# A change to a kernel

A Trainium2 kernel in raw Bass. Each change is traced through the code before it is run; then its result is given, and at the end why.

## The inputs

From the reference program:

~~~python
D_MODEL = 1024
BATCH = 1
SEQ = 128
DEPTH = 1
DEC_BATCH = 1
DEC_SEQ = 512
PAST_LEN = 128
GRID_W = 64
Q_BLOCK = 128
RMS_EPS = 1e-6
ROPE_THETA = 10000.0
N_MOD = 6
H_A = 8
KV_A = 2
HD_A = 128
H_B = 8
Q_LORA = 256
KV_LORA = 128
NOPE_B = 128
ROPE_B = 64
VD_B = 128
N_EXPERTS = 64
TOP_K = 8
N_GROUPS = 8
TOPK_GROUPS = 4
D_EXPERT = 256
D_SHARED = 256
ROUTED_SCALE = 2.5
EXPERT_BLOCK = 128
IN_SIZES = (H_A * HD_A, KV_A * HD_A, KV_A * HD_A, Q_LORA, KV_LORA, ROPE_B, D_MODEL, D_MODEL)
D_IN = H_A * HD_A + 2 * KV_A * HD_A + Q_LORA + KV_LORA + ROPE_B + 2 * D_MODEL
kernel_name = 'hybrid_gqa_mla_moe_diffusion_step'
~~~

The reference program's inputs, by name, type and shape:

~~~text
x_prompt: float32 [1, 128, 1024]
x_sample: float32 [1, 512, 1024]
c: float32 [1, 1024]
cache_gqa_k: float32 [1, 1, 2, 128, 128]
cache_gqa_v: float32 [1, 1, 2, 128, 128]
cache_mla_ckv: float32 [1, 1, 128, 128]
cache_mla_krope: float32 [1, 1, 128, 64]
c_ctx: float32 [1024]
w_mod: float32 [1, 1024, 6144]
b_mod: float32 [1, 6144]
norm1_g: float32 [1, 1024]
norm2_g: float32 [1, 1024]
w_in: float32 [1, 1024, 4032]
gqa_qn: float32 [1, 128]
gqa_kn: float32 [1, 128]
mla_qa_g: float32 [1, 256]
mla_kva_g: float32 [1, 128]
w_qb: float32 [1, 256, 1536]
w_kvb: float32 [1, 128, 2048]
mla_qn_nope: float32 [1, 128]
mla_qn_rope: float32 [1, 64]
mla_kn_nope: float32 [1, 128]
mla_kn_rope: float32 [1, 64]
w_oa: float32 [1, 1024, 1024]
w_ob: float32 [1, 1024, 1024]
w_out: float32 [1, 1024, 1024]
w_router: float32 [1, 1024, 64]
router_bias: float32 [1, 64]
w_e1: float32 [1, 64, 1024, 256]
w_e3: float32 [1, 64, 1024, 256]
w_e2: float32 [1, 64, 256, 1024]
w_s1: float32 [1, 1024, 256]
w_s3: float32 [1, 1024, 256]
w_s2: float32 [1, 256, 1024]
~~~

## The kernel

This version passes the check below. Parts that the changes do not touch are left out, as marked.

~~~python
from contextlib import ExitStack
import numpy as np
# ... lines 3 to 8 stand in the diff
AX_X = mybir.AxisListType.X
P = 128
D = 1024
SEQ, LAT, PAST = 128, 512, 128
TOK = SEQ + LAT
NT = TOK // P
KT = D // P
GRID_W = 64
EPS = 1e-6
THETA = 10000.0
N_MOD = 6
HA, KVA, HD = 8, 2, 128
HB, QL, KVL, NOPE, ROPE, VD = 8, 256, 128, 128, 64, 128
KEYS = TOK + PAST
NK = KEYS // P
NE, TOPK, NG, TOPG = 64, 8, 8, 4
FE = 256
ROUTED_SCALE = 2.5
BIG = 1e30
OVF = TOK * TOPK // P
NBLK = NE + OVF
RING = 4
C_QA, C_KA, C_VA = 0, 1024, 1280
C_CQ, C_CKV, C_KR = 1536, 1792, 1920
C_GA, C_GB = 1984, 3008
ZN = C_GA - C_KA
Z_K, Z_V, Z_CQ, Z_CKV, Z_KR = 0, 256, 512, 768, 896
def key_col(t):
    return 0 if t == 0 else P * (t + 1)
class Mem:
    def __init__(self, tensor):
        self.t = tensor
    def at(self, off, *shape, rows=P):
        n = int(np.prod(shape))
        v = self.t[0:rows, off:off + n]
        if len(shape) == 2:
            v = v.rearrange("p (a b) -> p a b", a=shape[0])
        if len(shape) == 3:
            v = v.rearrange("p (a b c) -> p a b c", a=shape[0], b=shape[1])
        return v
def program(nc, I, O, S):
    ctx = ExitStack()
    with ctx:
        build(nc, I, O, S, ctx)
def build(nc, I, O, S, ctx):
    def sb(name, shape, dt=F32):
        return ctx.enter_context(nc.sbuf_tensor(name, shape, dt))
    def sem(name):
# ... lines 57 to 62 stand in the diff
    oB = mem.at(M_OB, HB, TOK)
    ident = sb("ident", [P, P])
    cols = sb("cols", [P, 84])
    modc = sb("modc", [P, 16, 2])
    small = sb("small", [P, 128])
    nhalf = sb("nhalf", [P, 16])
    psum = ctx.enter_context(nc.psum_tensor("psum", [P, 4096], F32))
    def bank(b, n=1):
        return psum[:, b * 512:(b + n) * 512]
    CqA = mem.at(M_TB, NT, HD)
    SqA = mem.at(M_TB + 640, NT, HD)
    CkA = mem.at(M_TB + 1280, NT, HD)
    SkA = mem.at(M_TB + 1920, NT, HD)
    CqB = mem.at(M_TB + 2560, NT, ROPE)
    SqB = mem.at(M_TB + 2880, NT, ROPE)
    CkB = mem.at(M_TB + 3200, NT, ROPE)
    SkB = mem.at(M_TB + 3520, NT, ROPE)
    kTA = mem.at(M_TB + 3840, KVA, KEYS)
    vA = mem.at(M_TB + 5376, NK, KVA, HD)
    krT = mem.at(M_TB + 6912, KEYS, rows=ROPE)
    cqT = mem.at(M_TB + 7680, 2, TOK)
    ckvT = mem.at(M_TB + 8960, KEYS)
# ... lines 85 to 111 left out
    rows = mem.at(M_SC + 5120, 128, rows=84)
    xt = mem.at(M_SC, NT, D)
    sqd = mem.at(M_SC + 5248, D)
    gA = mem.at(M_R + 6144 + 7680, 4, HD)
    gB = mem.at(M_R + 6144 + 7680 + 512, 4, ROPE)
    wmod = [mem.at(M_OA + 4096 * b, KT, 512) for b in range(4)]
    wz = mem.at(M_R + 6144, KT, ZN)
    w_mod_v = I["w_mod"][0].rearrange("(k p) n -> p k n", p=P)
    w_in_v = I["w_in"][0].rearrange("(k p) n -> p k n", p=P)
    pm = bank(7)[:, 0:32].rearrange("p (c y) -> p c y", y=2)
    modr = mem.at(M_SC + 6272, 4, 512, rows=2)
    class Chain:
        def __init__(self, eng, s, n=0):
            self.eng, self.s, self.n = eng, s, n
        def __call__(self, ins):
            self.n = self.n + 1
            ins.then_inc(self.s, 1)
            self.eng.wait_ge(self.s, self.n)
    with nc.Block() as block:
        @block.sync
        def _(sp):
            sp.dma_start(rows[0:8, :], I["c_ctx"].rearrange("(k p) -> k p", p=P)).then_inc(s_rows, 16)
            sp.dma_start(rows[8:16, :], I["c"].rearrange("a (k p) -> (a k) p", p=P)).then_inc(s_rows, 16)
            sp.dma_start(rows[16:64, :], I["b_mod"].rearrange("a (k p) -> (a k) p", p=P)).then_inc(s_rows, 16)
            sp.dma_start(rows[64:72, :], I["norm1_g"].rearrange("a (k p) -> (a k) p", p=P)).then_inc(s_rows, 16)
            sp.dma_start(rows[72:80, :], I["norm2_g"].rearrange("a (k p) -> (a k) p", p=P)).then_inc(s_rows, 16)
            sp.dma_start(rows[80:82, :], I["mla_qa_g"].rearrange("a (k p) -> (a k) p", p=P)).then_inc(s_rows, 16)
            sp.dma_start(rows[82:83, :], I["mla_qn_nope"]).then_inc(s_rows, 16)
            sp.dma_start(rows[83:84, :], I["mla_kn_nope"]).then_inc(s_rows, 16)
# ... lines 141 to 149 left out
            for n, (dst, src, w) in enumerate((
# ... lines 151 to 153 left out
                sp.dma_start(dst[:, 0, :], src.to_broadcast([P, w])).then_inc(s_gain, 16)
                sp.dma_start(dst[:, 1, 0:h], src[:, h:w].to_broadcast([P, h])).then_inc(s_gain, 16)
                sp.dma_start(dst[:, 1, h:w], src[:, 0:h].to_broadcast([P, h])).then_inc(s_gain, 16)
            for dst, src in ((CqA, I["cos_a"]), (SqA, I["sin_a"]), (CqB, I["cos_b"]), (SqB, I["sin_b"])):
                sp.dma_start(dst, src.rearrange("(t p) w -> p t w", p=P)).then_inc(s_tabs, 16)
            sp.dma_start(wz, w_in_v[:, :, C_KA:C_GA]).then_inc(s_wz, 16)
        @block.gpsimd
        def _(pool):
            pool.memset(nhalf[:, :], -0.5).then_inc(s_p, 1)
            pool.memset(invlen[:, 0:2], 1.0 / HD).then_inc(s_p, 1)
            pool.memset(invlen[:, 2:3], 1.0 / QL).then_inc(s_p, 1)
            pool.memset(invlen[:, 3:4], 1.0 / KVL).then_inc(s_p, 1)
            pool.memset(invlen[:, 4:5], 1.0 / ROPE).then_inc(s_p, 1)
            pool.wait_ge(s_sqx, NT)
            pool.wait_ge(s_p, 5)
            pool.tensor_scalar(ss, ss, 1.0 / D, EPS, ALU.mult, ALU.add).then_inc(s_p, 1)
            pool.wait_ge(s_p, 6)
            pool.tensor_tensor(rstd, ss, nhalf[:, 0:NT], ALU.pow).then_inc(s_rstd, 1)
        @block.scalar
        def _(act):
            act.wait_ge(s_rows, 16 * 8)
            act.activation(rows[0:16, :], rows[0:16, :], ACT.Silu).then_inc(s_silu, 1)
            for t in range(NT):
                act.wait_ge(s_x[t], 16)
                if t:
                    act.wait_ge(s_sqx, t)
                act.activation(sqd, xt[:, t, :], ACT.Square, accum_out=ss[:, t:t + 1]).then_inc(s_sqx, 1)
            for c in range(4):
                act.wait_ge(s_mod1, c + 1)
                act.activation(modr[:, c, :], bank(c)[0:2, :], ACT.Copy).then_inc(s_modr, 1)
            act.wait_ge(s_A1, 3)
            for t in range(NT):
                y = min(t, 1)
                act.wait_ge(s_xT, t + 1)
                for k in range(4, 8):
                    ins = act.activation(hT[:, k, t * P:(t + 1) * P],
                                         bank(2 * (t % 2) + 1)[:, (k - 4) * P:(k - 3) * P], ACT.Identity,
                                         bias=modc[:, k, y:y + 1], scale=A1[:, k, y:y + 1])
                ins.then_inc(s_xeA, 1)
        @block.vector
        def _(dve):
# ... lines 195 to 212 left out
            for t in range(NT):
                y = min(t, 1)
                dve.wait_ge(s_xT, t + 1)
                for k in range(4):
                    ins = dve.tensor_scalar(hT[:, k, t * P:(t + 1) * P],
                                            bank(2 * (t % 2))[:, k * P:(k + 1) * P],
                                            A1[:, k, y:y + 1], modc[:, k, y:y + 1], ALU.mult, ALU.add)
                ins.then_inc(s_xeV, 1)
        @block.tensor
        def _(pe):
            pe.wait_ge(s_const, 16)
            pe.wait_ge(s_silu, 1)
            pe.transpose(bank(6)[:, 0:84], rows[0:84, :], ident[0:84, 0:84]).then_inc(s_rowsT, 1)
            pe.wait_ge(s_cols, 1)
            for c in range(4):
                for k in range(KT):
                    if k % (KT // 2) == 0:
                        pe.wait_ge(s_wm[2 * c + min(k, 1)], 16)
                    mm = pe.matmul(bank(c)[0:2, :], cols[:, k:k + 9:8], wmod[c][:, k, :],
                                   start=(k == 0), stop=(k == KT - 1))
                mm.then_inc(s_mod1, 1)
# ... lines 234 to 243 left out
                for k in range(KT):
                    tr = pe.transpose(bank(2 * (t % 2), 2)[:, k * P:(k + 1) * P],
                                      xt[:, t, k * P:(k + 1) * P], ident[:, :])
                tr.then_inc(s_xT, 1)
    zs = [mem.at(M_SC + 960 * b, ZN) for b in range(2)]
    zq = [mem.at(M_SC + 1920 + 960 * b, ZN) for b in range(2)]
    zn = [mem.at(M_SC + 3840 + 960 * b, ZN) for b in range(2)]
    rot = mem.at(M_SC + 5760, 256)
    kgB = mem.at(M_SC + 6016, KVL)
# ... lines 253 to 258 stand in the diff
    s_z = sem("s_z")
    s_zs = sem("s_zs")
    s_zq = sem("s_zq")
    s_zm = sem("s_zm")
    s_zr = sem("s_zr")
    s_zn = sem("s_zn")
    s_zT = sem("s_zT")
    s_zeV, s_zeA = sem("s_zeV"), sem("s_zeA")
    s_cache = sem("s_cache")
# ... lines 268 to 273 left out
    def project_gqa(pe, h, t):
        for k in range(KT):
            mm = pe.matmul(pZ[:, t * P:(t + 1) * P], hT[:, k, t * P:(t + 1) * P],
                           wq[:, k, bass.ds(h * HD, HD)], start=(k == 0), stop=(k == KT - 1))
        return mm
    def project_mla(pe, h, t):
        w = NOPE + ROPE
        for k in range(2):
            pe.matmul(pZ[:, t * P:(t + 1) * P], cqT[:, k, t * P:(t + 1) * P],
                      wqb[:, k, bass.ds(h * w, NOPE)], start=(k == 0), stop=(k == 1))
        for k in range(2):
            mm = pe.matmul(pZ[:, 640 + t * ROPE:640 + (t + 1) * ROPE], cqT[:, k, t * P:(t + 1) * P],
                           wqb[:, k, bass.ds(h * w + NOPE, ROPE)], start=(k == 0), stop=(k == 1))
        return mm
    with nc.Block() as block:
        @block.sync
        def _(sp):
            for g in range(KVA):
                sp.dma_start(cache[:, g * HD:(g + 1) * HD], I["cache_gqa_k"][0, 0, g]).then_inc(s_cache, 16)
                sp.dma_start(vA[:, 1, g, :], I["cache_gqa_v"][0, 0, g]).then_inc(s_vc, 16)
            sp.dma_start(cache[:, 256:384], I["cache_mla_ckv"][0, 0]).then_inc(s_cache, 16)
            sp.dma_start(cache[:, 384:448], I["cache_mla_krope"][0, 0]).then_inc(s_cache, 16)
            sp.dma_start(kgB, I["mla_kva_g"].to_broadcast([P, KVL])).then_inc(s_cache, 16)
            sp.dma_start(wq, w_in_v[:, :, C_QA:C_KA]).then_inc(s_wq, 16)
            sp.dma_start(wkvb, I["w_kvb"][0]).then_inc(s_wkvb, 16)
            sp.wait_ge(s_zn, 1)
            for g in range(KVA):
                sp.dma_start(O["gk"][0, 0, g], zn[0][:, Z_K + g * HD:Z_K + (g + 1) * HD]).then_inc(s_out, 16)
                sp.dma_start(O["gv"][0, 0, g], vA[:, 0, g, :]).then_inc(s_out, 16)
            sp.dma_start(O["ckv"][0, 0], zn[0][:, Z_CKV:Z_CKV + KVL]).then_inc(s_out, 16)
            sp.dma_start(O["kr"][0, 0], zn[0][:, Z_KR:Z_KR + ROPE]).then_inc(s_out, 16)
            sp.wait_ge(s_out, 16 * 6)
        @block.tensor
        def _(pe):
            pe.wait_ge(s_wz, 16)
            def project(t):
# ... lines 310 to 312 left out
                for c0, c1, bb in ((0, 512, b), (512, ZN, b + 1)):
                    for k in range(KT):
                        mm = pe.matmul(bank(bb)[:, 0:c1 - c0], hT[:, k, t * P:(t + 1) * P], wz[:, k, c0:c1],
                                       start=(k == 0), stop=(k == KT - 1))
                mm.then_inc(s_z, 1)
            def turn(t):
                if t < NT:
                    pe.wait_ge(s_zn, t + 1)
                    src = [zn[t % 2][:, o:o + w] for o, w in ((0, P), (P, P), (Z_CQ, P), (Z_CQ + P, P),
                                                              (Z_CKV, P), (Z_KR, ROPE))]
                    at = [0, 1, 2, 3, 4, 5]
                else:
                    pe.wait_ge(s_cache, 16 * 5)
                    src = [cache[:, o:o + w] for o, w in ((0, P), (P, P), (256, P), (384, ROPE))]
# ... lines 327 to 330 left out
                for a, s in zip(at, src):
# ... lines 332 to 345 left out
        def _(act):
            def take(t):
# ... lines 348 to 350 left out
                act.activation(zs[t % 2], psum[:, 1024 * (t % 2):1024 * (t % 2) + ZN], ACT.Copy).then_inc(s_zs, 1)
                act.wait_ge(s_zs, t + 1)
                act.activation(vA[:, key_col(t) // P, :, :].rearrange("p g d -> p (g d)"),
                               zs[t % 2][:, Z_V:Z_V + 256], ACT.Copy)
                act.activation(zq[t % 2], zs[t % 2], ACT.Square).then_inc(s_zq, 1)
            def untangle(t):
                act.wait_ge(s_zT, t + 1)
                c = key_col(t) if t < NT else P
                act.activation(ckvT[:, c:c + P], bank(5)[:, 0:P], ACT.Copy)
                act.activation(krT[:, c:c + P], bank(5)[0:ROPE, P:2 * P], ACT.Copy).then_inc(s_zeA, 1)
# ... lines 361 to 368 left out
        def _(pool):
            for t in range(NT):
                pool.wait_ge(s_zm, t + 1)
                pool.tensor_scalar(ss, ss, EPS, None, ALU.add).then_inc(s_p2, 1)
                pool.wait_ge(s_p2, t + 1)
                pool.tensor_tensor(rstd, ss, nhalf[:, 0:5], ALU.pow).then_inc(s_zr, 1)
        @block.vector
        def _(dve):
# ... lines 377 to 381 left out
            for q, k, raw, g, w, scale in ((CqA, CkA, CqA, gA, HD, SCALE_A), (SqA, SkA, SqA, gA, HD, SCALE_A),
                                           (CqB, CkB, CqB, gB, ROPE, SCALE_B), (SqB, SkB, SqB, gB, ROPE, SCALE_B)):
                swapped = int(raw is SqA or raw is SqB)
                chain(dve.tensor_tensor(k, raw, over(g[:, 2 + swapped, :], w), ALU.mult))
                chain(dve.tensor_tensor(q, raw, over(g[:, swapped, :], w), ALU.mult))
# ... lines 387 to 424 left out
            def untangle(t):
                dve.wait_ge(s_zT, t + 1)
                c = key_col(t) if t < NT else P
                ins = dve.tensor_copy(kTA[:, :, c:c + P], bank(4)[:, 0:256].rearrange("p (g d) -> p g d", g=KVA))
                if t < NT:
                    for j in range(2):
                        ins = dve.tensor_scalar(cqT[:, j, t * P:(t + 1) * P], bank(4)[:, (2 + j) * P:(3 + j) * P],
                                                cols[:, 80 + j:81 + j], None, ALU.mult)
                ins.then_inc(s_zeV, 1)
# ... lines 434 to 443 left out
    qTh = mem.at(M_SC + 2560, TOK)
    qrT = mem.at(M_SC + 3200, TOK, rows=ROPE)
# ... lines 446 to 450 left out
    rsum = small[:, 56:61]
    rinv = small[:, 64:69]
    hss = small[:, 72:82]
    hrs = small[:, 88:98]
    MODS = 4
    wmh = mem.at(M_OB + KT * HA * HD, KT, 512)
    modrow = mem.at(M_R + 11264, MODS * D, rows=2)
    gainrow = mem.at(M_R + 11264 + MODS * D, D, rows=2)
    pM = bank(7)[0:2, :]
# ... lines 460 to 467 stand in the diff
    def attend(kind, oT, kT_of, v_of):
        mla = kind == "b"
        names = ("S", "nm", "exp", "ri", "pn", "T", "TeV", "TeA", "Z", "sq", "ss", "ms", "rs", "qn", "rot", "q",
                 "QT", "qe", "O", "Oe", "C", "Ce", "vh", "qr") + (() if mla else ("wm", "br", "M", "Me", "mr"))
        s = {n: nc.alloc_semaphore(name=f"s_{kind}_{n}") for n in names}
        nh = HA
        NS = 2 if mla else 1
        with nc.Block() as block:
# ... lines 476 to 483 stand in the diff
                    sp.dma_start(modrow, I["b_mod"][:, 2 * D:6 * D].to_broadcast([2, MODS * D])).then_inc(s["br"], 16)
                    sp.dma_start(gainrow, I["norm2_g"].to_broadcast([2, D])).then_inc(s["br"], 16)
                    sp.dma_start(wmh, w_mod_v[:, :, 2 * D:2 * D + 512]).then_inc(s["wm"], 16)
                    with sp.Fori(1, nh) as h:
                        sp.wait_ge(s["M"], h)
                        sp.dma_start(wmh, w_mod_v[:, :, bass.ds(h * 512 + 2 * D, 512)]).then_inc(s["wm"], 16)
                    sp.wait_ge(s["mr"], 1)
                    sp.dma_start(S["mod_rows"].rearrange("(v y) d -> y v d", y=2),
                                 modrow.rearrange("y (v d) -> y v d", v=MODS)).then_inc(s_mrow, 16)
                    sp.wait_ge(s_mrow, 16)
            @block.tensor
            def _(pe):
                def project(h, t):
                    mm = (project_mla if mla else project_gqa)(pe, h, t)
                    if t == NT - 1:
                        mm.then_inc(s["Z"], 1)
# ... lines 500 to 511 left out
                def scores(h, t):
# ... lines 513 to 519 left out
                    parts = [(0, 0, P)] if t == 0 else [(0, 2 * P, LAT), (LAT, P, P)]
                    for o, c, w in parts:
                        mm = pe.matmul(pS[:, o:o + w], q, kT(c, w), start=True, stop=not mla)
                        if mla:
                            mm = pe.matmul(pS[:, o:o + w], r, krT[:, c:c + w], start=False, stop=True)
                    mm.then_inc(s["S"], 1)
# ... lines 526 to 534 left out
                def values(h, t):
# ... lines 536 to 545 left out
                    for j, kt in enumerate(KEY_TILES):
                        mm = pe.matmul(pO[:, (t - 1) * P:t * P], vh[:, kt, :], pT[:, j, (t - 1) * P:t * P],
                                       start=(j == 0), stop=(j == 4))
                    if t == NT - 1:
                        mm.then_inc(s["O"], 1)
                def modulation(h, part):
                    if part == 0:
                        pe.wait_ge(s["wm"], 16 * (h + 1))
                        pe.wait_ge(s["Ce"], h + 1)
                    for k in range(4 * part, 4 * part + 4):
                        mm = pe.matmul(pM, cols[:, k:k + 9:8], wmh[:, k, :], start=(k == 0), stop=(k == KT - 1))
                    if part == 1:
                        mm.then_inc(s["M"], 1)
# ... lines 559 to 581 left out
                with pe.Fori(0, nh - 1) as h:
# ... lines 583 to 585 left out
            def _(act):
# ... lines 587 to 590 left out
                def take_q(h):
                    act.wait_ge(s["QT"], h + 1)
                    if mla:
                        act.activation(qTh, pZ[:, 0:TOK], ACT.Copy, scale=qk_gain).then_inc(s["qe"], 1)
                    else:
                        act.activation(qTh, pZ[:, 0:TOK], ACT.Copy).then_inc(s["qe"], 1)
                def take_r(h):
                    act.wait_ge(s["qr"], h + 1)
                    act.activation(qrT, pZ[0:ROPE, 0:TOK], ACT.Copy).then_inc(s["qe"], 1)
                def take_p(h, t):
                    act.wait_ge(s["T"], NT * h + t + 1)
                    act.activation(pT[:, 4, (t - 1) * P:t * P], pT_ps[:, 512:640], ACT.Copy).then_inc(s["TeA"], 1)
                def head(h, more):
                    for t in range(NT):
                        w = P if t == 0 else 640
                        if t == 3:
                            act.wait_ge(s["C"], h + 1)
                            act.activation(oT[:, bass.ds(h, 1), 0:P].rearrange("p a t -> p (a t)"), pC, ACT.Copy)\
# ... lines 609 to 624 left out
                    act.activation(oT[:, bass.ds(h, 1), P:TOK].rearrange("p a t -> p (a t)"), pO,
                                   ACT.Copy).then_inc(s["Oe"], 1)
# ... lines 627 to 631 left out
                with act.Fori(0, nh - 1) as h:
# ... lines 633 to 635 left out
            def _(pool):
                ns = NT * NS
                def prep(h):
                    pool.wait_ge(s["ms"], h + 1)
                    pool.tensor_tensor(hrs[:, 0:ns], hss[:, 0:ns], nhalf[:, 0:ns], ALU.pow).then_inc(s["rs"], 1)
                def copy_v(h):
                    pool.tensor_copy(vh, v_of(h)).then_inc(s["vh"], 1)
                prep(0)
                copy_v(0)
                with pool.Fori(0, nh - 1) as h:
                    prep(h + 1)
                    pool.wait_ge(s["O"], h + 1)
                    copy_v(h + 1)
            @block.vector
            def _(dve):
# ... lines 651 to 657 left out
                def sums(h):
                    dve.wait_ge(s["sq"], h + 1)
                    a = hz[:, 0:640].rearrange("p (t d) -> p t d", t=NT)
                    ins = dve.tensor_reduce(hss[:, 0:NT], a, AX_X, ALU.add)
                    if mla:
                        b = hz[:, 640:960].rearrange("p (t d) -> p t d", t=NT)
                        ins.then_inc(s["ss"], 1)
# ... lines 665 to 670 left out
                    else:
                        ins.then_inc(s["ss"], 1)
# ... lines 673 to 683 left out
                def rotate(h, part):
                    if part == 0:
# ... lines 686 to 711 left out
                def take_mod(h):
                    dve.wait_ge(s["M"], h + 1)
                    row = modrow[:, bass.ds(h * 512, 512)]
# ... lines 715 to 738 left out
                with dve.Fori(0, nh - 1) as h:
# ... lines 740 to 746 left out
        nc.clear_and_free_semaphores(list(s.values()))
        nc.all_engine_barrier()
    def kT_gqa(h):
        return lambda c, w: kTA[:, h // (HA // KVA), c:c + w] if isinstance(h, int) else \
            kTA[:, bass.ds(h // (HA // KVA), 1), c:c + w].rearrange("p a k -> p (a k)")
    def v_gqa(h):
        if isinstance(h, int):
            return vA[:, :, h // (HA // KVA), :]
        return vA[:, :, bass.ds(h // (HA // KVA), 1), :].rearrange("p k a d -> p k (a d)")
    attend("a", oA, kT_gqa, v_gqa)
    kB = mem.at(M_R, HB, KEYS)
    vB = mem.at(M_R + 6144, NK, HB, VD)
# ... lines 759 to 764 left out
    KV = NOPE + VD
    pKV = [psum[:, 1536 * b:1536 * (b + 1)].rearrange("p (k c) -> p k c", c=KV) for b in range(2)]
    pKT = psum[:, 3072:3072 + KEYS]
    with nc.Block() as block:
        @block.sync
        def _(sp):
            sp.dma_start(wqb, I["w_qb"][0].rearrange("(k p) n -> p k n", p=P)).then_inc(s_wqb, 16)
        @block.tensor
        def _(pe):
            pe.wait_ge(s_wkvb, 16)
            def expand(h, b, first=False):
                if not first:
                    pe.wait_ge(sk["v"], h)
                for kt in range(NK):
                    mm = pe.matmul(pKV[b][:, kt, :], ckvT[:, kt * P:(kt + 1) * P], wkvb[:, bass.ds(h * KV, KV)],
                                   start=True, stop=True)
                mm.then_inc(sk["kv"], 1)
# ... lines 782 to 788 left out
            with pe.Fori(0, HB // 2 - 1) as i:
# ... lines 790 to 800 left out
        def _(act):
            def squares(h, b):
                act.wait_ge(sk["kv"], h + 1)
                act.activation(kz[b].rearrange("p (k d) -> p k d", k=NK), pKV[b][:, :, 0:NOPE], ACT.Square)\
                   .then_inc(sk["sq"], 1)
            def take_v(h, b):
                act.wait_ge(sk["kn"], h + 1)
                act.activation(vB[:, :, bass.ds(h, 1), :].rearrange("p k a d -> p k (a d)"), pKV[b][:, :, NOPE:KV],
                               ACT.Copy).then_inc(sk["v"], 1)
            act.sem_inc(sk["v"], 1)
            squares(0, 0)
            with act.Fori(0, HB // 2 - 1) as i:
                for b in range(2):
                    squares(2 * i + b + 1, 1 - b)
                    take_v(2 * i + b, b)
            squares(HB - 1, 1)
            take_v(HB - 2, 0)
            take_v(HB - 1, 1)
        @block.gpsimd
        def _(pool):
            with pool.Fori(0, HB // 2) as i:
                for b in range(2):
                    pool.wait_ge(sk["ms"], 2 * i + b + 1)
                    pool.tensor_tensor(krs[b], kss[b], nhalf[:, 0:NK], ALU.pow).then_inc(sk["rs"], 1)
        @block.vector
        def _(dve):
# ... lines 827 to 836 left out
            def take(h):
                dve.wait_ge(sk["T"], h + 1)
                dve.tensor_copy(kB[:, bass.ds(h, 1), :].rearrange("p a k -> p (a k)"), pKT).then_inc(sk["e"], 1)
# ... lines 840 to 843 left out
            with dve.Fori(0, HB // 2 - 1) as i:
                for b in (1, 0):
                    h = 2 * i + 2 - b
                    norm(h, b)
                    take(h - 1)
                    sums(h + 1, 1 - b)
            norm(HB - 1, 1)
            take(HB - 2)
            take(HB - 1)
# ... lines 853 to 928 stand in the diff
    xres = [mem.at(M_TB + 5120 + 1024 * b, D) for b in range(2)]
    h2 = mem.at(M_TB + 7168, D)
    h2p = mem.at(M_TB + 8192, D)
    wr = mem.at(M_OB + 3072, KT, NE)
    rbias = mem.at(M_SC + 8392, NE)
    sc = mem.at(M_OB + 3584, NT, NE)
    RS1, RS2 = small[:, 0:1], small[:, 1:2]
    sel = mem.at(M_OB + 3904, NT, NE)
    wn = mem.at(M_OB + 4224, NT, NE)
    rsc = mem.at(M_OB + 4544, 576)
# ... lines 939 to 941 left out
    cst = sb("cst", [P, 128 + 128 + 64 + 64 + 1 + 64 + 64])
# ... lines 943 to 947 left out
    tabs = mem.at(M_TB + 9288, NBLK + RING, 4).bitcast(I32)
    w13 = [mem.at(M_R + 6144 * ((u + 1) % RING), 2, KT, FE) for u in range(RING)]
    w2 = [mem.at(M_R + 6144 * ((u + 1) % RING) + 4096, 2, D) for u in range(RING)]
    SH = RING - 1
# ... lines 952 to 966 left out
    def select(dve, t):
# ... lines 968 to 970 left out
        for g in range(NG):
            ins = dve.max(gm8[:, g, :], bia[:, g * 8:g * 8 + 8])
        chain(ins)
# ... lines 974 to 997 left out
    with nc.Block() as block:
        @block.sync
        def _(sp):
            sp.wait_ge(s_mrow, 16)
            sp.dma_start(xres[0], I["x_prompt"][0]).then_inc(s_xr[0], 16)
            for r, a in enumerate((2, 3, 6, 7, 4, 5, 0, 1)):
# ... lines 1004 to 1008 left out
            for a, n in enumerate(("w_s1", "w_s3")):
# ... lines 1010 to 1023 left out
        def _(pe):
            pe.wait_ge(s_wout, 16)
            def out_proj(t):
                if t >= 2:
                    pe.wait_ge(sr["x"], 2 * (t - 2) + 2)
                for c in range(2):
                    for k in range(KT):
                        mm = pe.matmul(bank(2 * (t % 2) + c), mT[:, k, t * P:(t + 1) * P],
                                       wout[:, k, c * 512:(c + 1) * 512], start=(k == 0), stop=(k == KT - 1))
                mm.then_inc(sr["a"], 1)
# ... lines 1034 to 1041 left out
            def router(t):
# ... lines 1043 to 1048 left out
                for k in range(KT):
                    mm = pe.matmul(bank(6)[:, t * NE:(t + 1) * NE], h2T[:, k, t * P:(t + 1) * P], wr[:, k, :],
                                   start=(k == 0), stop=(k == KT - 1))
                mm.then_inc(sr["lg"], 1)
# ... lines 1053 to 1060 left out
        def _(act):
            for t in range(NT):
                act.wait_ge(sr["x"], 2 * t + 2)
                if t >= 1:
                    act.wait_ge(sr["hp"], t)
                    act.wait_ge(s_hp, 16 * t)
                act.activation(h2p, x1[:, t, :], ACT.Square, accum_out=RS1).then_inc(sr["sq"], 1)
                act.wait_ge(sr["h"], 2 * t + 2)
                act.activation(h2p.rearrange("q (k p) -> q k p", k=KT), h2.rearrange("q (p k) -> q k p", k=KT),
                               ACT.Copy).then_inc(sr["hp"], 1)
                act.wait_ge(sr["T"], t + 1)
                act.activation(h2T[:, 4:8, t * P:(t + 1) * P], bank(5).rearrange("p (k t) -> p k t", k=4), ACT.Copy)\
                   .then_inc(sr["teA"], 1)
                act.wait_ge(sr["lg"], t + 1)
                act.activation(sc[:, t, :], bank(6)[:, t * NE:(t + 1) * NE], ACT.Sigmoid).then_inc(sr["sc"], 1)
        @block.gpsimd
        def _(pool):
            for t in range(NT):
                pool.wait_ge(sr["sq"], t + 1)
                pool.tensor_scalar(RS1, RS1, 1.0 / D, EPS, ALU.mult, ALU.add).then_inc(sr["ms"], 1)
                pool.wait_ge(sr["ms"], t + 1)
                pool.tensor_tensor(RS2, RS1, nhalf[:, 0:1], ALU.pow).then_inc(sr["rs"], 1)
# ... lines 1083 to 1109 left out
    ysh = mem.at(M_OA + 2048, NT, D)
    B0 = M_TB + 5120
# ... lines 1112 to 1115 left out
    def rv(n, *shape):
        off = n * 320
        v = rt[:, off:off + int(np.prod(shape))]
# ... lines 1119 to 1126 left out
    eqb = mem.at(M_OB + 2048, TOPK * NE)
    ove = sb("ove", [1, P], I32)
    nblk = sb("nblk", [1, 1], I32)
# ... lines 1130 to 1147 left out
    def load_w13(sp, n, u):
        for a in range(2):
            sp.dma_start(w13[u][:, a], w13_src[a][:, bass.ds(n, 1)].rearrange("p e k n -> p (e k) n"))\
              .then_inc(s_w13[u], 16)
    def load_w2(sp, n, u):
        sp.dma_start(w2[u], w2_src[:, bass.ds(n, 1)].rearrange("p e f n -> p (e f) n")).then_inc(s_w2[u], 16)
    xg = [mem.at(B0 + 768 + 1024 * b, D) for b in range(2)]
    xT = mem.at(B0 + 2816, KT, P)
    yb = mem.at(M_OB + 2560, D)
    held = sb("held", [1, 2])
    gi = [sb(f"gi{b}", [P, 1], I32) for b in range(2)]
    si = sb("si", [P, 1], I32)
# ... lines 1160 to 1164 left out
    def wslot(tab, n, w):
        return tab[:, bass.ds(n, 1), w:w + 1].rearrange("p n w -> p (n w)")
    with nc.Block() as block:
        @block.sync
        def _(sp):
            for u in range(SH):
                load_w13(sp, u, u)
                load_w2(sp, u, u)
            for t in range(NT - 1):
                sp.wait_ge(sh["ye"], t + 1)
                sp.dma_start(S["sums"][t * P:(t + 1) * P, :], ysh[:, t, :]).then_inc(s_acc, 16)
            sp.wait_ge(s_tsc, 16 * NT * TOPK)
            sp.dma_start(tabs[:, 0:NBLK, :], S["slots"].rearrange("(p n) w -> p n w", n=NBLK)).then_inc(s_tab, 16)
            sp.wait_ge(sh["ye"], NT)
            sp.dma_start(S["sums"][(NT - 1) * P:NT * P, :], ysh[:, NT - 1, :]).then_inc(s_acc, 16)
        @block.tensor
        def _(pe):
            def up(t):
                if t >= 1:
                    pe.wait_ge(sh["g"], t)
                for k in range(KT):
                    mm = pe.matmul(bank(0).rearrange("p (a n) -> p a n", a=2), h2T[:, k, t * P:(t + 1) * P],
                                   w13[SH][:, :, k, :], start=(k == 0), stop=(k == KT - 1))
                mm.then_inc(sh["h"], 1)
# ... lines 1189 to 1193 left out
            def down(t):
# ... lines 1195 to 1197 left out
                for c in range(2):
                    for f in range(2):
                        mm = pe.matmul(bank(2 + c), gT[:, f, :], w2[SH][:, f, c * 512:(c + 1) * 512],
                                       start=(f == 0), stop=(f == 1))
                mm.then_inc(sh["y"], 1)
# ... lines 1203 to 1206 left out
            for t in range(NT):
                for a in range(t + 1):
                    mm = pe.matmul(bank(4)[:, t * NE:(t + 1) * NE], tri if a == t else ones, sel[:, a, :],
                                   start=(a == 0), stop=(a == t))
            mm.then_inc(s_pos, 1)
            for t in range(NT):
                mm = pe.matmul(bank(5)[0:NE, 0:1], sel[:, t, :], ones[:, 0:1], start=(t == 0), stop=(t == NT - 1))
            mm.then_inc(s_cnt, 1)
# ... lines 1215 to 1227 left out
        def _(act):
            def silu(t):
                act.wait_ge(sh["h"], t + 1)
                act.activation(hs, bank(0)[:, 0:FE], ACT.Silu).then_inc(sh["si"], 1)
            silu(0)
            for t in range(NT):
                act.wait_ge(sh["T"], t + 1)
                act.activation(gT.rearrange("p f t -> p (f t)"), bank(1)[:, 0:256], ACT.Copy).then_inc(sh["te"], 1)
                if t + 1 < NT:
                    act.wait_ge(sh["g"], t + 1)
                    silu(t + 1)
                act.wait_ge(sh["y"], t + 1)
                act.activation(ysh[:, t, :], bank(2, 2), ACT.Copy).then_inc(sh["ye"], 1)
        @block.gpsimd
        def _(pool):
            pool.wait_ge(s_tin, 16)
            for n in range(NT * TOPK):
                if n % TOPK == 0:
                    pool.wait_ge(s_k8, 2 * (n // TOPK + 1))
                pool.indirect_dma_start(out=S["slots"], out_offset=bass.IndirectOffsetOnAxis(ap=kidx[:, n:n + 1], axis=0),
                                        in_=recs[:, n, :], in_offset=None,
                                        bounds_check=P * NBLK - 1, oob_is_err=False).then_inc(s_tsc, 16)
            pool.wait_ge(s_tab, 16)
            pool.wait_ge(s_hp, 16 * NT)
            pool.wait_ge(se["z"], 2)
            for n in range(2):
                pool.tensor_copy(gi[n][:, :], wslot(tabs, n, 0)).then_inc(se["gi"], 1)
                pool.wait_ge(se["gi"], n + 1)
                pool.indirect_dma_start(out=xg[n], out_offset=None, in_=S["h2"],
                                        in_offset=bass.IndirectOffsetOnAxis(ap=gi[n][:, 0:1], axis=0),
                                        bounds_check=TOK - 1, oob_is_err=False).then_inc(s_xg[n], 16)
# ... lines 1259 to 1319 left out
    with nc.Block() as block:
        def run(eng, step, total=None):
# ... lines 1322 to 1371 left out
        def _(pool):
# ... lines 1373 to 1375 left out
            def step(n, i, u, guard):
                first = isinstance(n, int)
                def gather():
# ... lines 1379 to 1384 left out
                    pool.indirect_dma_start(out=xg[u % 2], out_offset=None, in_=S["h2"],
                                            in_offset=bass.IndirectOffsetOnAxis(ap=gi[u % 2][:, 0:1], axis=0),
                                            bounds_check=TOK - 1, oob_is_err=False).then_inc(s_xg[u % 2], 16)
                def scatter():
# ... lines 1389 to 1397 left out
                    pool.indirect_dma_start(out=S["sums"], out_offset=bass.IndirectOffsetOnAxis(ap=si[:, 0:1], axis=0),
                                            in_=yb, in_offset=None, compute_op=ALU.add,
                                            bounds_check=TOK - 1, oob_is_err=False).then_inc(s_sc, 16)
# ... lines 1401 to 1405 left out
        def _(pe):
            def step(n, i, u, guard):
# ... lines 1408 to 1412 left out
                def down():
# ... lines 1414 to 1419 left out
                    for c in range(2):
                        for f in range(2):
                            mm = pe.matmul(pY[:, c * 512:(c + 1) * 512], gT[:, f, :],
                                           w2[v][:, f, c * 512:(c + 1) * 512], start=(f == 0), stop=(f == 1))
                    mm.then_inc(se["y"], 1)
# ... lines 1425 to 1429 left out
                def up():
# ... lines 1431 to 1433 left out
                    for k in range(KT):
                        mm = pe.matmul(pH.rearrange("p (a n) -> p a n", a=2), xT[:, k, :], w13[u][:, :, k, :],
                                       start=(k == 0), stop=(k == KT - 1))
                    mm.then_inc(se["u"], 1)
# ... lines 1438 to 1496 left out
        def _(sp):
            for t in range(NT):
                sp.dma_start(yt[:, t, :], S["sums"][t * P:(t + 1) * P, :]).then_inc(s_yt[t], 16)
        @block.scalar
        def _(act):
            for t in range(NT):
                act.wait_ge(s_cc, t + 1)
                dst = O["yp"][0] if t == 0 else O["ys"][0, (t - 1) * P:t * P, :]
                act.dma_start(dst, yt[:, t, :]).then_inc(s_fin, 16)
            act.wait_ge(s_fin, 16 * NT)
        @block.vector
        def _(dve):
            for t in range(NT):
                r = yt[:, t, :]
                dve.wait_ge(s_yt[t], 16)
                dve.tensor_tensor(r, r, g2b[:, min(t, 1), :], ALU.mult).then_inc(s_cb, 1)
                dve.wait_ge(s_cb, t + 1)
                dve.tensor_tensor(r, r, x1[:, t, :], ALU.add).then_inc(s_cc, 1)
# ... lines 1515 to 1553 left out
def kernel(**inputs):
# ... lines 1555 to 1557 left out
    arrays, ins = {}, {}
    for name, a in [(n, inputs[n]) for n in _INS] + list(constants().items()):
        a = np.ascontiguousarray(a)
        arrays[f"in_{name}"] = a
        ins[name] = nc.dram_tensor(f"in_{name}", a.shape, mybir.dt.from_np(a.dtype), kind="ExternalInput").ap()
    outs = {n: nc.dram_tensor(f"out_{n}", s, F32, kind="ExternalOutput").ap() for n, s in _OUTS}
    scratch = {
        "mod_rows": nc.dram_tensor("mod_rows", [8, D], F32, kind="Internal").ap(),
        "h2": nc.dram_tensor("h2", [TOK, D], F32, kind="Internal").ap(),
        "slots": nc.dram_tensor("slots", [P * NBLK, 4], I32, kind="Internal").ap(),
        "sums": nc.dram_tensor("sums", [TOK, D], F32, kind="Internal").ap(),
# ... lines 1569 to 1572 left out
~~~

## The check

Each version is built for the chip and then run in the instruction-level simulator with its race detector on. The run must end, and the outputs must be finite and agree with the reference within bounds. A version can fail by a data race, a semaphore race, a deadlock, NaN or inf, wrong values, a read of memory that it has not written, or a refusal by the build. The simulator fills memory that was never written with NaN and refuses most reads of bytes that still belong to an earlier tile.

## Change 1, to the kernel above

~~~diff
--- before.py
+++ after.py
@@ -3,6 +3,7 @@
 import concourse.bass as bass
 from concourse import mybir
 F32 = mybir.dt.float32
+F32R = mybir.dt.float32r
 I32 = mybir.dt.int32
 ALU = mybir.AluOpType
 ACT = mybir.ActivationFunctionType
@@ -57,6 +58,7 @@
         return ctx.enter_context(nc.semaphore(name))
     M_H, M_OA, M_OB, M_R, M_SC, M_TB = 0, 5120, 10240, 15360, 31744, 40320
     M_END = M_TB + 9728
+    mem_at = -(-nc.sbuf_base // 32) * 32
     mem = Mem(sb("mem", [P, M_END]))
     hT = mem.at(M_H, KT, TOK)
     oA = mem.at(M_OA, HA, TOK)
@@ -253,6 +255,7 @@
     cache = mem.at(M_SC + 6144, 448)
     wq = mem.at(M_OB, KT, HA * HD)
     wqb = mem.at(M_R + 12288, 2, HB * (NOPE + ROPE))
+    wkvb_at = -(-nc.sbuf_base // 32) * 32
     wkvb = sb("wkvb", [P, HB * (NOPE + VD)])[:, :]
     s_wqb = sem("s_wqb")
     s_wkvb = sem("s_wkvb")
@@ -460,8 +463,8 @@
     PROJECT = ((0, 1), (2, 3), (4,), (), ())
     s_mrow = sem("s_mrow")
     KEY_TILES = [2, 3, 4, 5, 1]
-    wm = [[mem.at(M_R + 4096 * b + 1024 * q, KT, P) if b or q > 1 else
-           wkvb[:, 1024 * q:1024 * (q + 1)].rearrange("p (k n) -> p k n", k=KT) for q in range(4)] for b in range(2)]
+    wraw = [wkvb.rearrange("p (q k n) -> p q k n", q=2, k=KT),
+            mem.at(M_TB + 4096, 2048).rearrange("p (q k n) -> p q k n", q=2, k=KT)]
     w_oa_v = I["w_oa"][0].rearrange("(k p) n -> p k n", p=P)
     w_ob_v = I["w_ob"][0].rearrange("(k p) n -> p k n", p=P)
     s_mwf = sem("s_mwf")
@@ -476,8 +479,8 @@
             if mla:
                 @block.sync
                 def _(sp):
-                    for wt, w, c in ((wm[0][0], w_in_v, C_GA), (wm[0][1], w_oa_v, 0)):
-                        sp.dma_start(wt, w[:, :, c:c + P]).then_inc(s_mwf, 16)
+                    for q, w, c in ((0, w_in_v, C_GA), (1, w_oa_v, 0)):
+                        sp.dma_start(wraw[0][:, q], w[:, :, c:c + P]).then_inc(s_mwf, 16)
             else:
                 @block.sync
                 def _(sp):
@@ -853,76 +856,136 @@
     attend("b", oB,
            lambda h: (lambda c, w: kB[:, bass.ds(h, 1), c:c + w].rearrange("p a k -> p (a k)")),
            lambda h: vB[:, :, bass.ds(h, 1), :].rearrange("p k a d -> p k (a d)"))
-    mT = mem.at(M_R + 8192, KT, TOK)
+    HALF = TOK // 2
+    def parts(name, byte, dt=F32R):
+        return nc.alloc_sbuf_tensor_at(name, [P, KT, TOK], dt, offset=byte)
+    def wparts(name, byte, dt=F32R):
+        return nc.alloc_sbuf_tensor_at(name, [P, 2, KT, P], dt, offset=byte)
+    hRaw = parts("h_raw", mem_at + 4 * M_H, F32)
+    oARaw, oBRaw = parts("oa_raw", mem_at + 4 * M_OA, F32), parts("ob_raw", mem_at + 4 * M_OB, F32)
+    wRaw = [wparts("w_raw0", wkvb_at, F32), wparts("w_raw1", mem_at + 4 * (M_TB + 4096), F32)]
+    hHi, hLo = parts("h_hi", mem_at + 4 * M_R), parts("h_lo", mem_at + 4 * M_H)
+    oAHi, oALo = parts("oa_hi", mem_at + 4 * (M_R + 5120)), parts("oa_lo", mem_at + 4 * M_OA)
+    oBHi, oBLo = parts("ob_hi", mem_at + 4 * M_OA), parts("ob_lo", mem_at + 4 * M_OB)
+    mT = mem.at(M_R + 10240, KT, TOK)
+    whi = [wparts(f"w_hi{b}", mem_at + 4 * (M_TB + 2048 * b)) for b in range(2)]
+    wlo = [wparts("w_lo0", wkvb_at), wparts("w_lo1", mem_at + 4 * (M_TB + 4096))]
     wout = mem.at(M_SC, KT, D)
-    HALF = TOK // 2
-    sig = [mem.at(M_TB + 640 * b, 2, HALF) for b in range(2)]
-    mx = [mem.at(M_TB + 1280 + 640 * b, 2, HALF) for b in range(2)]
+    sig = [mem.at(M_TB + 6144 + HALF * f, HALF) for f in range(2)]
+    part = [mem.at(M_TB + 6784 + HALF * f, HALF) for f in range(2)]
     s_mw = [sem(f"s_mw{b}") for b in range(2)]
     s_wout = sem("s_wout")
-    names = ("mm", "sig", "x", "m")
-    sg = {n: [sem(f"s_g_{n}{f}") for f in range(2)] for n in names}
+    names = ("wh", "wl", "xh", "xl", "g", "mm", "sig", "x", "m")
+    sg = {n: sem(f"s_g_{n}") for n in names}
     with nc.Block() as block:
+        def over_chunks(eng, do):
+            for phase in range(2):
+                do(phase, 8 * phase, 0, 0)
+                do(phase, 8 * phase + 1, 1, 1)
+                with eng.Fori(1, KT // 2) as i:
+                    for b in range(2):
+                        do(phase, 2 * i + 8 * phase + b, 2 * i + b, b)
         @block.sync
         def _(sp):
-            def load(j, b, skip=0):
-                for q, (w, c) in list(enumerate(((w_in_v, C_GA), (w_oa_v, 0), (w_in_v, C_GB), (w_ob_v, 0))))[skip:]:
-                    sp.dma_start(wm[b][q], w[:, :, bass.ds(j * P + c, P)]).then_inc(s_mw[b], 16)
-            load(0, 0, 2)
-            load(1, 1)
-            sp.dma_start(wout, I["w_out"][0].rearrange("(k p) n -> p k n", p=P)).then_inc(s_wout, 16)
-            with sp.Fori(1, KT // 2) as i:
-                for b in range(2):
-                    sp.wait_ge(sg["mm"][1], 2 * i - 1 + b)
-                    load(2 * i + b, b)
+            def load(phase, c, j, b):
+                if isinstance(c, int) and c == 0:
+                    return
+                if not (isinstance(c, int) and c == 1):
+                    sp.wait_ge(sg["mm"], c - 1)
+                for q, (w, o) in enumerate((((w_in_v, C_GA), (w_oa_v, 0)), ((w_in_v, C_GB), (w_ob_v, 0)))[phase]):
+                    sp.dma_start(wraw[b][:, q], w[:, :, bass.ds(j * P + o, P)]).then_inc(s_mw[b], 16)
+                if isinstance(c, int) and c == 1:
+                    sp.dma_start(wout, I["w_out"][0].rearrange("(k p) n -> p k n", p=P)).then_inc(s_wout, 16)
+            over_chunks(sp, load)
         @block.tensor
         def _(pe):
-            def chunk(i, b, first):
-                if not (first and b == 0):
-                    pe.wait_ge(s_mw[b], 64 * (i + 1) - (0 if b else 32))
-                for f in range(2):
-                    if not first:
-                        pe.wait_ge(sg["m"][f], 2 * i + b)
-                    for q, src in enumerate((hT, oA, hT, oB)):
-                        if first and b == 0 and f == 0 and q in (0, 2):
-                            if q == 0:
-                                pe.wait_ge(s_mwf, 32)
-                            else:
-                                pe.wait_ge(s_mw[0], 32)
+            def chunk(phase, c, j, b):
+                pe.wait_ge(sg["wl"], c + 1)
+                if not (isinstance(c, int) and c < 2):
+                    pe.wait_ge(sg["m"], 2 * c - 2)
+                for q, (hi, lo) in enumerate((((hHi, hLo), (oAHi, oALo)), ((hHi, hLo), (oBHi, oBLo)))[phase]):
+                    for f in range(2):
+                        cols_ = slice(f * HALF, (f + 1) * HALF)
+                        out = bank(4 * b + 2 * q + f)[:, 0:HALF]
                         for k in range(KT):
-                            mm = pe.matmul(bank(4 * f + q)[:, 0:HALF], wm[b][q][:, k, :],
-                                           src[:, k, f * HALF:(f + 1) * HALF], start=(k == 0), stop=(k == KT - 1))
-                    mm.then_inc(sg["mm"][f], 1)
-            chunk(0, 0, True)
-            chunk(0, 1, False)
-            with pe.Fori(1, KT // 2) as i:
-                for b in range(2):
-                    chunk(i, b, False)
+                            if isinstance(c, int) and j == 0 and f == 0 and (phase == 0 or q == 1):
+                                pe.wait_ge(sg["xl"], 8 * (q + phase) + k + 1)
+                            pe.matmul(out, whi[b][:, q, k, :], hi[:, k, cols_], start=(k == 0), stop=False)
+                            pe.matmul(out, whi[b][:, q, k, :], lo[:, k, cols_], start=False, stop=False)
+                            mm = pe.matmul(out, wlo[b][:, q, k, :], hi[:, k, cols_], start=False,
+                                           stop=(k == KT - 1))
+                    mm.then_inc(sg["g" if q == 0 else "mm"], 1)
+            over_chunks(pe, chunk)
         @block.scalar
         def _(act):
-            def gates(j, f, first):
-                act.wait_ge(sg["mm"][f], j + 1)
-                if not first:
-                    act.wait_ge(sg["m"][f], j)
-                for g in range(2):
-                    ins = act.activation(sig[f][:, g, :], bank(4 * f + 2 * g)[:, 0:HALF], ACT.Sigmoid)
-                ins.then_inc(sg["sig"][f], 1)
-            for f in range(2):
-                gates(0, f, True)
-            with act.Fori(1, KT) as j:
+            def weights_hi(c, b):
+                if isinstance(c, int) and c == 0:
+                    act.wait_ge(s_mwf, 32)
+                elif b == 0:
+                    act.wait_ge(s_mw[0], 16 * c)
+                else:
+                    act.wait_ge(s_mw[1], 16 * (c + 1))
+                act.activation(whi[b][:, :, :, :], wRaw[b][:, :, :, :], ACT.Copy).then_inc(sg["wh"], 1)
+            def rows_hi(hi, raw):
+                for k in range(KT):
+                    act.activation(hi[:, k, :], raw[:, k, :], ACT.Copy).then_inc(sg["xh"], 1)
+            def do(phase, c, j, b, last=False):
+                if isinstance(c, int) and c == 0:
+                    weights_hi(0, 0)
+                    rows_hi(hHi, hRaw)
+                    rows_hi(oAHi, oARaw)
+                if isinstance(c, int) and c == 8:
+                    act.wait_ge(sg["mm"], 8)
+                    rows_hi(oBHi, oBRaw)
+                if not last:
+                    weights_hi(c + 1, 1 - b)
+                act.wait_ge(sg["g"], c + 1)
+                if not (isinstance(c, int) and c == 0):
+                    act.wait_ge(sg["m"], 2 * c)
                 for f in range(2):
-                    gates(j, f, False)
+                    ins = act.activation(sig[f], bank(4 * b + f)[:, 0:HALF], ACT.Sigmoid)
+                ins.then_inc(sg["sig"], 1)
+            for phase in range(2):
+                do(phase, 8 * phase, 0, 0)
+                do(phase, 8 * phase + 1, 1, 1)
+                with act.Fori(1, KT // 2 - phase) as i:
+                    for b in range(2):
+                        do(phase, 2 * i + 8 * phase + b, 2 * i + b, b)
+            do(1, 14, 6, 0)
+            do(1, 15, 7, 1, last=True)
+        @block.gpsimd
+        def _(pool):
+            def weights_lo(phase, c, j, b):
+                pool.wait_ge(sg["wh"], c + 1)
+                pool.tensor_tensor(wlo[b][:, :, :, :], wRaw[b][:, :, :, :], whi[b][:, :, :, :].bitcast(F32), ALU.subtract).then_inc(sg["wl"], 1)
+            over_chunks(pool, weights_lo)
         @block.vector
         def _(dve):
-            with dve.Fori(0, KT) as j:
+            def rows_lo(n, hi, lo, raw):
+                for k in range(KT):
+                    dve.wait_ge(sg["xh"], 8 * n + k + 1)
+                    dve.tensor_tensor(lo[:, k, :], raw[:, k, :], hi[:, k, :].bitcast(F32), ALU.subtract).then_inc(sg["xl"], 1)
+            def combine(phase, c, j, b):
+                if isinstance(c, int) and c == 0:
+                    rows_lo(0, hHi, hLo, hRaw)
+                    rows_lo(1, oAHi, oALo, oARaw)
+                if isinstance(c, int) and c == 8:
+                    rows_lo(2, oBHi, oBLo, oBRaw)
+                dve.wait_ge(sg["sig"], c + 1)
+                dve.wait_ge(sg["mm"], c + 1)
                 for f in range(2):
-                    dve.wait_ge(sg["sig"][f], j + 1)
-                    for g in range(2):
-                        dve.tensor_tensor(mx[f][:, g, :], sig[f][:, g, :], bank(4 * f + 2 * g + 1)[:, 0:HALF],
-                                          ALU.mult).then_inc(sg["x"][f], 1)
-                    dve.wait_ge(sg["x"][f], 2 * j + 2)
-                    dve.tensor_tensor(mT[:, bass.ds(j, 1), f * HALF:(f + 1) * HALF].rearrange("p a t -> p (a t)"),
-                                      mx[f][:, 0, :], mx[f][:, 1, :], ALU.add).then_inc(sg["m"][f], 1)
+                    m = mT[:, bass.ds(j, 1), f * HALF:(f + 1) * HALF].rearrange("p a t -> p (a t)")
+                    y = bank(4 * b + 2 + f)[:, 0:HALF]
+                    if phase == 0:
+                        dve.tensor_tensor(m, sig[f], y, ALU.mult).then_inc(sg["m"], 1)
+                    else:
+                        dve.tensor_tensor(part[f], sig[f], y, ALU.mult).then_inc(sg["x"], 1)
+                if phase == 1:
+                    dve.wait_ge(sg["x"], 2 * c - 14)
+                    for f in range(2):
+                        m = mT[:, bass.ds(j, 1), f * HALF:(f + 1) * HALF].rearrange("p a t -> p (a t)")
+                        dve.tensor_tensor(m, m, part[f], ALU.add).then_inc(sg["m"], 1)
+            over_chunks(dve, combine)
     modb = mem.at(M_OA, 8, D)
     h2T = hT
     x1 = mem.at(M_TB, NT, D)
~~~

### Trace

1. Hunks in order.
- `F32R` is added.
- `mem_at`, `wkvb_at` record byte offsets of `mem`, `wkvb`.
- `wm` becomes `wraw[0]` (`wkvb`) and `wraw[1]` (`M_TB + 4096`, 2048 words).
- The MLA prefetch writes `wraw[0][:, q]` on `s_mwf`.
- The merge block is rewritten: 16 chunks `c`, hi/lo split, three float32r matmuls per k. New aliases: `hRaw/hHi/hLo`, `oA*`, `oB*`, `wRaw/whi/wlo`. `mT` moves to `M_R + 10240`; `sig`, `part` move; single semaphores `wh, wl, xh, xl, g, mm, sig, x, m`; banks `4*b + 2*q + f`.

2. Layout, in words of `mem`.
- `hHi` 15360–20480, `oAHi` 20480–25600, `mT` 25600–30720, below `wout` at 31744–39936.
- `whi[0]` M_TB+0..2048, `whi[1]` 2048..4096, `wraw[1]` 4096..6144, `sig` 6144..6784, `part` 6784..7424, below 9728.
- `oBHi` sits on `M_OA`, the bytes of `oARaw` and `oALo`. `hLo`, `oBLo`, `wlo` overwrite their raw sources in place, element for element.
- No new space is taken. `mem_at` and `wkvb_at` round `nc.sbuf_base` up to 32 just before the allocation; the Trainium skill does not say how the allocator aligns.

3. First reads under new names. `hRaw`, `oARaw`, `oBRaw` cover `hT`, `oA`, `oB`, written in earlier blocks; `attend` ends with `nc.all_engine_barrier()`. `wRaw[b]` covers the DMA target `wraw[b]`. The hi/lo names are written by ACT, DVE or Pool before PE reads them. The bytes are written in every case, though the raw names are never the written name.

4. Operand legality. The weight DMAs are fp32 to fp32, so SP is allowed; the Trainium skill, "DMA: Bandwidth & Descriptors", confines a float32r destination to GpSimd, and the code avoids one. Pool touches SBUF only. Each matmul writes 320 columns of one bank. DVE takes one PSUM input per instruction. Both matmul operands are float32r. On ACT, DVE and Pool writing a float32r output, the Trainium skill does not say.

5. `s_mw` counts. Slot 0 loads c = 2, 4, …, 14 at 32 each: after c the value is 32·c/2 = 16c, matching `wait_ge(s_mw[0], 16 * c)` (c=2: 32, c=8: 128). Slot 1 loads c = 1, 3, …: 16(c+1) (c=1: 32, c=15: 256). Load c+2 waits `mm >= c+1`, which follows consumption of load c, so only one pair is in flight per semaphore and each wait equals the full count. `weights_hi(c + 1, 1 - b)` receives an expression in loops and a static slot; c=0 uses `s_mwf >= 32`.

6. Can load c overwrite `wraw[b]` early? It waits `mm >= c - 1`, chunk c−2 finished on PE. That chunk read `wlo[b]` there, after `wl >= c-1`, hence after Pool and ACT read it. Load 1 has no wait; `M_TB + 4096` was last used by the attention block, behind the barrier. Closed.

7. Can `weights_hi(c+1)` overwrite `whi[1-b]` while chunk c−1 reads it? ACT first waits on `s_mw` for load c+1, which SP issued after `mm >= c`, chunk c−1 done. Ordered through the DMA. Pool's write of `wlo` follows `wh >= c + 1`, the same chain.

8. `xh`/`xl`. ACT gives 1–8 for h, 9–16 for oA, 17–24 for oB. DVE waits `8n + k + 1`. PE at c=0: q=0 waits k+1, q=1 waits 8+k+1; at c=8, q=1 waits 8·2+k+1. All match, and f=1 follows on the same queue. `rows_hi(oBHi)` overwrites `oALo` after `mm >= 8`, when chunk 7 has ended; DVE's last read of `oARaw` precedes `xl = 16`, which PE consumed at chunk 0.

9. `g`, `mm`. The `then_inc` line is at the level of `for f`, so one increment per q per chunk: `g = mm = c+1` after chunk c. Matmuls complete in program order (the Trainium skill, "PSUM — Partial Sum Buffer"), so the last one covers both f.

10. `m` and bank reuse. Phase 0 gives two per chunk from the multiplies, phase 1 two from the adds: `m = 2(c+1)` after combine c. PE chunk c waits `2c - 2`, combine c−2 complete, the last DVE reader of banks 4b+2, 4b+3. ACT's read of banks 4b, 4b+1 precedes `sig >= c-1`, which that combine waited on. In phase 1 the adds follow `x`, so they cover the PSUM reads. ACT reads banks 4b+f while PE writes 4b+2+f: different banks. Sigmoid c waits `m >= 2c` before overwriting `sig`.

11. `x` and DVE neighbours. After chunk c, x = 2(c−7) = 2c−14: c=8 gives 2, c=15 gives 16. Correct.
Question: is the write of `part[f]` at c=9 ordered after the add of c=8 that reads it? DVE has no direct wait on `m`, but it waits `sig >= 10`, incremented by ACT after `m >= 18`, both adds of c=8. Closed.
Question: does the add at c=8 read `mT[:, 0]` safely? `sig >= 9` follows `m >= 16`, all phase 0 writes. At c=1, `sig >= 2` follows `m >= 2`. Closed.
ACT: `rows_hi` and `weights_hi` write disjoint regions with no self-read.

12. Deadlock run. ACT: wh=1, xh to 16, waits load 1 (unconditional), wh=2, waits g≥1. Pool: wl=1; DVE xl; PE chunk 0. ACT do(1): `weights_hi(2)` needs load 2, needing mm≥1, which PE gives unaided. do(c) needs mm≥c, chunk c−1, needing wl≥c (given in do(c−2)) and m≥2c−4 (sigmoid c−3 done). At c=8: ACT waits mm≥8, writes `oBHi`, then `weights_hi(9)`; DVE finishes combine 7, does `rows_lo(2)`; PE q=1 proceeds. ACT loops: phase 0 covers c=2..7, phase 1 `Fori(1, 3)` covers 10..13, then 14, 15. Sixteen in all; no cycle.

13. Values. Phase 0: m = sigmoid(h·W_GA) × (oA·W_oa); phase 1 adds sigmoid(h·W_GB) × (oB·W_ob), as before. hi·hi + hi·lo + lo·hi omits only lo·lo. `start` on the first matmul of each bank only. Matmul output partitions 128, moving 320.

14. Following blocks. `h2T = hT` and `modb` on `M_OA` are rewritten later, so the destroyed `hT` is not needed. `x1` at `M_TB` overwrites `whi` in the next block. `mT` reaches `M_R + 15360`, overlapping `w13/w2` slots u=0 and u=1 (6144..18432); `w13[SH]` is at `M_R + 0`, clear of `mT`; the `w_s1` loads in the next block are left out. Slot loads u=0..2 come a block after `out_proj`. The removed `s_mw[0]` wait for the skipped pair has no remaining use.

15. Weighing. No counting, ordering or value fault is found. The riskiest access is `rows_hi(oBHi, oBRaw)` over `oALo`, closed by `act.wait_ge(sg["mm"], 8)`. Residual risk lies in builder handling of float32r engine outputs and aliased tensors, which the printed lines do not decide. The forecast is a pass.

Verdict before the run: it passes the check (chance of passing: 66 in 100).

### Result

The version read memory that it had not written, or went out of bounds.

~~~text
RuntimeError: Attempt to read data for sbuf tensor w_raw0_2395 (id: 16) accessed memory that's potentially conflicting with
  - wkvb (line 56, 
~~~

## Trying a fix

The message refuses a read made under the name `w_raw0`; the conflicting owner it lists first is `wkvb`, and the list is cut there. The prefetch in `attend("b", ...)` writes `wraw[0][:, q]`, a view of `wkvb`. The merge block's first ACT instruction, `weights_hi(0, 0)`, then reads the same bytes through `wRaw[0]`, a second allocation at `wkvb_at` that nothing writes. The line defining `wRaw` set this off. Step 3 noticed the unwritten names but accepted them. `w_raw1`, `h_raw`, `oa_raw` and `ob_raw` repeat the slip over `mem`. A repair must read each raw operand under the name that wrote it: `wraw`, `hT`, `oA`, `oB`, already fp32 and equally shaped. The hi and lo tensors are written under their own names before reading, so they can stay.

~~~diff
--- before.py
+++ after.py
@@ -862,7 +862,6 @@
     def wparts(name, byte, dt=F32R):
         return nc.alloc_sbuf_tensor_at(name, [P, 2, KT, P], dt, offset=byte)
-    hRaw = parts("h_raw", mem_at + 4 * M_H, F32)
-    oARaw, oBRaw = parts("oa_raw", mem_at + 4 * M_OA, F32), parts("ob_raw", mem_at + 4 * M_OB, F32)
-    wRaw = [wparts("w_raw0", wkvb_at, F32), wparts("w_raw1", mem_at + 4 * (M_TB + 4096), F32)]
+    hRaw, oARaw, oBRaw = hT, oA, oB
+    wRaw = wraw
     hHi, hLo = parts("h_hi", mem_at + 4 * M_R), parts("h_lo", mem_at + 4 * M_H)
     oAHi, oALo = parts("oa_hi", mem_at + 4 * (M_R + 5120)), parts("oa_lo", mem_at + 4 * M_OA)
~~~

Every raw read now uses the tensor that last wrote its bytes, and each later DMA into `wraw[b]` claims them back from `wlo[b]`. Shapes, addresses and semaphore counts stay as they were, and no space is added. The remaining risk is that the float32r aliases overlap `mem` and `wkvb`: ownership coarser than bytes would refuse a raw row after `hLo` overwrites its neighbour. Build rules or values behind the first fault could also show. A pass is more likely than not. Chance of passing: 72 in 100.

The patched version was refused by the build.

~~~text
DOES NOT COMPILE: (TensorTensor: I-3511)Source Kernel "kernel:"File "kernel.py",line 966 [INTERNAL_ERROR] [NCC_IBIR228] State buffer allocation failed: total size of tensors that need to be allocated in state buffer to execute I-3511 exceeds state buffer per-partition capacity.
Total accessed bytes per partition: 241160
Tensor details:
mem: 200192 Bytes per Partition and total of: 25624576 Bytes in SB
h_hi_2392: 20480 Bytes per Partition and total of: 2621440 Bytes in SB
h_lo_2393: 20480 Bytes per Partition and total of: 2621440 Bytes in SB
SB partition size: 229376
[cut]
~~~

### A second try, on top of the first

The build now stops at a size rule, so the run does not show whether the refused read is gone; the first patch fell short by exposing this limit. The rule sums the whole tensors that one instruction touches. In `rows_lo` the subtraction reads `raw` (now `mem`) and `h_hi`, and writes `h_lo`: 200192 + 20480 + 20480 = 241152 bytes, 8 under the printed total of 241160 and above 229376. The raw aliases had kept `mem` out of that sum. The oA and oB rows repeat it. With the raw reads kept on `mem`, the aliases can shrink: one `[P, TOK]` tensor per `k` takes 2560 bytes, giving 200192 + 5120 = 205312. The weight subtraction for `b = 1` totals 216576 and fits already.

~~~diff
--- before.py
+++ after.py
@@ -859,5 +859,5 @@
     HALF = TOK // 2
     def parts(name, byte, dt=F32R):
-        return nc.alloc_sbuf_tensor_at(name, [P, KT, TOK], dt, offset=byte)
+        return [nc.alloc_sbuf_tensor_at(f"{name}{k}", [P, TOK], dt, offset=byte + 4 * TOK * k) for k in range(KT)]
     def wparts(name, byte, dt=F32R):
         return nc.alloc_sbuf_tensor_at(name, [P, 2, KT, P], dt, offset=byte)
@@ -910,7 +910,7 @@
                             if isinstance(c, int) and j == 0 and f == 0 and (phase == 0 or q == 1):
                                 pe.wait_ge(sg["xl"], 8 * (q + phase) + k + 1)
-                            pe.matmul(out, whi[b][:, q, k, :], hi[:, k, cols_], start=(k == 0), stop=False)
-                            pe.matmul(out, whi[b][:, q, k, :], lo[:, k, cols_], start=False, stop=False)
-                            mm = pe.matmul(out, wlo[b][:, q, k, :], hi[:, k, cols_], start=False,
+                            pe.matmul(out, whi[b][:, q, k, :], hi[k][:, cols_], start=(k == 0), stop=False)
+                            pe.matmul(out, whi[b][:, q, k, :], lo[k][:, cols_], start=False, stop=False)
+                            mm = pe.matmul(out, wlo[b][:, q, k, :], hi[k][:, cols_], start=False,
                                            stop=(k == KT - 1))
                     mm.then_inc(sg["g" if q == 0 else "mm"], 1)
@@ -928,5 +928,5 @@
             def rows_hi(hi, raw):
                 for k in range(KT):
-                    act.activation(hi[:, k, :], raw[:, k, :], ACT.Copy).then_inc(sg["xh"], 1)
+                    act.activation(hi[k][:, :], raw[:, k, :], ACT.Copy).then_inc(sg["xh"], 1)
             def do(phase, c, j, b, last=False):
                 if isinstance(c, int) and c == 0:
@@ -964,5 +964,5 @@
                 for k in range(KT):
                     dve.wait_ge(sg["xh"], 8 * n + k + 1)
-                    dve.tensor_tensor(lo[:, k, :], raw[:, k, :], hi[:, k, :].bitcast(F32), ALU.subtract).then_inc(sg["xl"], 1)
+                    dve.tensor_tensor(lo[k][:, :], raw[:, k, :], hi[k][:, :].bitcast(F32), ALU.subtract).then_inc(sg["xl"], 1)
             def combine(phase, c, j, b):
                 if isinstance(c, int) and c == 0:
~~~

Each alias starts at `byte + 4 * TOK * k`, so every row keeps its address, and the largest instruction sum among the split rows falls to about 205312 bytes, well under 229376. Order, counts and values are unchanged, and `k` is a Python integer at each use. The risk left is the simulator's ownership tracking, not yet reached: raw reads of `mem` follow alias writes to other bytes of it. If ownership goes by bytes, this passes, which is the likelier outcome. Chance of passing: 77 in 100.

The patched version passed the check.

The run confirms both patches together: no refused read or size error remains, and `mem` reads after alias writes to other bytes are accepted. The first patch alone was refused by the build, the second was not tested without the first, and the patched version was not run on a chip. If `mem_at` and `wkvb_at` are true addresses, the program does as before and only the check is quieted. The hi/lo split and its overlap stay; the cost is 48 small tensors instead of six.

## Why change 1 failed

Most reads must go through the tensor that owns the bytes; the rule is the check's. The old kernel read slices such as `wm[0][0]` of the written tensor. The build's size rule counts each tensor that an instruction touches in full, even where tensors overlap.

By the code, the first read follows both prefetch DMAs (2 × 16 = 32). If `wkvb_at` is exact, a chip would read the right weights and only the checker objects (not run).

The trace in hindsight. Step 3 reached the fault and let it go: "The bytes are written in every case, though the raw names are never the written name." It assumed that written bytes suffice, although the check's text refuses most reads of bytes that still belong to an earlier tile. Step 15 named only a vague residual risk in "aliased tensors" and wrongly said that the printed lines do not decide it.

The size error was no miss of the trace: it came with the first try's return to `mem`. The patched version keeps the direct raw reads and splits the row aliases by `k`.

The semaphore counts in steps 5 to 11 recount correctly.

To carry over. When a change lays a new tensor over live bytes with `alloc_sbuf_tensor_at`, check that the bytes read under the new name were last written under that name. In this check, data written through an existing tensor must, for most reads, be read through that tensor or a view of it. Then add up the full sizes of the tensors that each instruction touches.
